# A change to a kernel

A Trainium2 kernel in Tile for eight cores. Each change is traced through the code before it is run; then its result is given, and at the end why.

## The inputs

From the reference program:

~~~python
D_MODEL = 2048
BATCH = 1
SEQ = 256
DEPTH = 1
CHUNK = 64
N_META = 16
N_HEADS = 32
N_KV_HEADS = 8
HEAD_DIM = 64
GQA_GROUP = N_HEADS // N_KV_HEADS
WINDOW = 128
WINDOW_CHUNKS = WINDOW // CHUNK
N_BUCKETS = 32
MAX_DISTANCE = 128
SSD_EXPAND = 2
D_INNER = SSD_EXPAND * D_MODEL
SSD_HEAD_DIM = 64
SSD_HEADS = D_INNER // SSD_HEAD_DIM
SSD_GROUPS = 8
HEADS_PER_GROUP = SSD_HEADS // SSD_GROUPS
D_STATE = 128
CONV_WIDTH = 4
D_FF = 4 * D_MODEL
LN_EPS = 1e-5
RMS_EPS = 1e-5
ALPHA = (2 * DEPTH) ** 0.25
BETA = (8 * DEPTH) ** -0.25
NEG_INF = -1e30
Q_DIM = N_HEADS * HEAD_DIM
KV_DIM = N_KV_HEADS * HEAD_DIM
BC_DIM = SSD_GROUPS * D_STATE
XBC_DIM = D_INNER + 2 * BC_DIM
SPLIT_SIZES = (D_MODEL, D_MODEL, Q_DIM, KV_DIM, KV_DIM, D_INNER, XBC_DIM, SSD_HEADS)
SPLIT_POINTS = [int(v) for v in np.cumsum(SPLIT_SIZES)[:-1]]
IN_DIM = int(sum(SPLIT_SIZES))
V_START = SPLIT_POINTS[3]
V_END = SPLIT_POINTS[4]
kernel_name = "hybrid_swa_sink_ssd_sqrelu_deepnorm_meta"
~~~

The reference program's inputs, by name, type and shape, before any split over the cores:

~~~text
x: bfloat16 [1, 256, 2048]
meta_tokens: bfloat16 [16, 2048]
rel_bias: bfloat16 [32, 32]
ln_in_g: bfloat16 [2048]
ln_in_b: bfloat16 [2048]
w_in: bfloat16 [1, 2048, 17472]
b_in: bfloat16 [1, 17472]
conv_w: bfloat16 [1, 4, 6144]
conv_b: bfloat16 [1, 6144]
dt_bias: bfloat16 [1, 64]
a_log: bfloat16 [1, 64]
d_skip: bfloat16 [1, 64]
ssd_norm_w: bfloat16 [1, 4096]
attn_sinks: bfloat16 [1, 32]
w_attn_br: bfloat16 [1, 2048, 2048]
w_ssd_br: bfloat16 [1, 4096, 2048]
w_out: bfloat16 [1, 2048, 2048]
ln1_g: bfloat16 [1, 2048]
ln1_b: bfloat16 [1, 2048]
w_up: bfloat16 [1, 2048, 8192]
w_down: bfloat16 [1, 8192, 2048]
ln2_g: bfloat16 [1, 2048]
ln2_b: bfloat16 [1, 2048]
~~~

## The kernel

This version passes the check below. Parts that the changes do not touch are left out, as marked.

~~~python
import math
import numpy as np
import ml_dtypes
from concourse import mybir
import concourse.bass as bass
BF = mybir.dt.bfloat16
F32 = mybir.dt.float32
ACT = mybir.ActivationFunctionType
ALU = mybir.AluOpType
AX = mybir.AxisListType
A8 = ("core_a", "core_b", "hbm")
RG = [list(range(8))]
NT = 272
ALPHA = 2.0 ** 0.25
EPS = 1e-5
SYNC = mybir.DependencyInfo(mybir.DependencyClass.Sync, mybir.DependencyReason.DATA)
def input_shard_spec():
    return {
        "rel_bias": (None, A8),
        "dt_bias": (None, A8),
        "a_log": (None, A8),
        "d_skip": (None, A8),
# ... lines 23 to 30 left out
def _bucket(rel):
    n = abs(rel)
    base = 16 if rel > 0 else 0
    if n < 8:
        return base + n
    nf = np.float32(max(n, 1))
    v = np.log(nf / np.float32(8)) / np.float32(math.log(128 / 8)) * np.float32(8)
    return base + min(8 + int(v), 15)
# ... lines 39 to 55 left out
def kernel(tc, ins, outs):
    nc = tc.nc
    V, S, G, T, SP = nc.vector, nc.scalar, nc.gpsimd, nc.tensor, nc.sync
    c_id, c_bf, c_blk, c_oh = _consts(nc)
    fscr = nc.dram_tensor("f_scratch", (4, 336), BF)
    pid = SP.partition_id()
    ds = bass.ds
    out_d = outs[0][0] if len(outs[0].shape) == 3 else outs[0]
    with tc.sbuf_pool(name="sb", bufs=1) as sb, \
         tc.sbuf_pool(name="wk", bufs=2) as wk, \
         tc.psum_pool(name="pm", bufs=4) as pm, \
         tc.psum_pool(name="pt", bufs=2) as pt, \
         tc.psum_pool(name="pss", bufs=2) as pss, \
         tc.manual_schedule(engines={mybir.EngineType.PE, mybir.EngineType.Pool, mybir.EngineType.DVE,
                                       mybir.EngineType.Activation}):
        def st(name, shape, dt=BF, tag=None):
            return sb.tile(list(shape), dt, name=name, tag=tag or name)
        def s2(shape, dt=F32, name="s2"):
            n = 512 if dt == F32 else 1024
            t_ = wk.tile([128, n], dt, name=name + ("f" if dt == F32 else "b"), tag="s2", bufs=6)
            if len(shape) == 2:
                return t_[:, :shape[1]]
            return t_[:, :shape[1] * shape[2]].rearrange("p (a b) -> p a b", a=shape[1])
        def mm(name="mm"):
            return pm.tile([128, 512], F32, name=name, tag="mm")
        def ssp(name="ssp"):
            return pss.tile([128, 512], F32, name=name, tag="ssp")
        def trp(shape, name="tr"):
            return pt.tile(list(shape), BF, name=name, tag="tr")
        vec = lambda k: ins[k][:] if len(ins[k].shape) == 1 else ins[k][0]
        x_in = ins["x"][0] if len(ins["x"].shape) == 3 else ins["x"]
        xab = st("xab", [128, 2, 2048], BF, "xab")
        xm = st("xm8", [128, 256])
        ident_t = st("ident", [128, 128])
        rows, rows2 = st("rows", [64, 128]), st("rows2", [32, 128])
        V.memset(rows[:], 0.0)
        V.memset(rows2[:], 0.0)
        pos, cur = {}, [0, 0]
        def put(name, n, eng, src, view=None):
            k = int(name in ("bq", "bg0", "bg1", "nw", "sink", "dsk", "g1", "b1"))
            a = cur[k]
            pos[name] = a + 64 * k
            dst = (rows, rows2)[k][a:a + n, :]
            eng.dma_start(out=view(dst) if view else dst, in_=src)
            cur[k] = a + n
        r16 = lambda k: vec(k).rearrange("(a b) -> a b", b=128)
        S.dma_start(out=xm[:], in_=ins["meta_tokens"].rearrange("t (a f) -> (t a) f", a=8))
        for i, eng in ((0, SP), (1, S)):
            for c in range(2):
                eng.dma_start(out=xab[:, i, c * 1024:(c + 1) * 1024], in_=x_in[i * 128:i * 128 + 128, c * 1024:(c + 1) * 1024])
        G.dma_start(out=ident_t[:], in_=c_id[:, :])
        blk = st("blk", [128, 128], F32)
        G.dma_start(out=blk[:], in_=c_blk[:, :])
# ... lines 109 to 117 left out
        def wload(dst, src, depth=3):
            i = SP.dma_start(out=dst, in_=src)
            if len(chain) >= depth:
                tc.add_manual_dep(i.ins, chain[-depth].ins.name, SYNC, reason="bound the weight queue")
            chain.append(i)
# ... lines 123 to 125 left out
        def small(k=2):
            for _ in range(k):
                if smalls:
                    smalls.pop(0)()
        def sput(name, n, src):
            smalls.append(lambda: put(name, n, SP, src))
        cwr = st("cwr", [6, 4, 128], BF, "xdtm")
# ... lines 133 to 139 left out
        def bk():
            a = cur[0]
            pos["bk"] = a
            for i in range(2):
                SP.dma_start(out=rows[a:a + 1, i * 64:i * 64 + 64], in_=bi[ds(pid * 64 + 6144, 64)].unsqueeze(0))
            cur[0] += 1
# ... lines 146 to 158 left out
        rev, gt_b, le_b = (cbf[:, i * 128:(i + 1) * 128] for i in range(3))
        w_x = st("w_x", [128, 16, 512], BF, "W0")
        w_vdt = st("w_vdt", [128, 16, 72])
        def load_x(i):
            c, k = i // 2 * 256, i % 2 * 8
            wload(w_x[:, k:k + 8, c:c + 256], wi[:, k:k + 8, ds(pid * 512 + 11264 + c, 256)])
# ... lines 165 to 199 left out
        w_u, w_d = [], []
# ... lines 201 to 211 left out
        G.dma_start(out=oh[:], in_=c_oh[:, :])
        rb = st("rb", [32, 4])
        G.dma_start(out=rb[:], in_=ins["rel_bias"][:, :])
        dta_in = st("dta_in", [128, 16])
        G.dma_start(out=dta_in[:, 0:8], in_=ins["dt_bias"][0].unsqueeze(0).broadcast_to([128, 8]))
        G.dma_start(out=dta_in[:, 8:16], in_=ins["a_log"][0].unsqueeze(0).broadcast_to([128, 8]))
        ones_b = s2([128, 512], BF, name="ones")
        V.memset(ones_b[:], 1.0)
        nhalf = st("nhalf", [128, 1], F32)
        V.memset(nhalf[:], -0.5)
        def warm_up(n):
            p = ssp("warm")
            for i in range(n):
                T.matmul(p[:], lhsT=ones_b[:, :128], rhs=ones_b[:, :512], start=True, stop=True)
# ... lines 226 to 228 left out
        hT = st("hT", [128, 16, NT])
        tok = {"m": (xm, 16, 0), "a": (xab[:, 0], 128, 16), "b": (xab[:, 1], 128, 144)}
        rst = st("rst", [128, 3], F32)
        sms = st("sms", [128, 8], F32)
        mv = st("mva", [128, 2], F32)
        bs = st("bsa", [128, 4, 6], F32)
        mst_ = st("mstat", [128, 12], F32)
# ... lines 236 to 240 left out
        def weave(big, small, first=0, every=4):
            small = list(small)
            for i, f in enumerate(big):
                f()
                if small and i >= first and (i - first) % every == every - 1:
                    small.pop(0)()
            for f in small:
                f()
        def group(out, lhs, rhs, n=16):
            return [lambda kt=kt: T.matmul(out, lhsT=lhs(kt), rhs=rhs(kt), start=kt == 0, stop=kt == n - 1, skip_group_check=True)
                    for kt in range(n)]
        def bn(i):
            V.bn_stats(bs[:, i], xa[:, i * 512:(i + 1) * 512])
        warm_up(7)
        bn(0)
        V.bn_stats(mst_[:, 0:6], xm[:])
        V.bn_aggr(mst_[:, 6:8], mst_[:, 0:6])
        V.scalar_tensor_tensor(mst_[:, 7:8], mst_[:, 6:7], mst_[:, 6:7], mst_[:, 7:8], ALU.mult, ALU.add)
        p = ssp("pmean")
        T.matmul(p[:, :2], lhsT=blk[:], rhs=mst_[:, 6:8], start=True, stop=True)
        S.copy(mst_[:, 8:10], p[:, 0:2])
        G.tensor_tensor(mst_[:, 10:11], mst_[:, 8:9], mst_[:, 8:9], ALU.mult)
        G.tensor_tensor(mst_[:, 10:11], mst_[:, 9:10], mst_[:, 10:11], ALU.subtract)
        G.tensor_scalar(mst_[:, 10:11], mst_[:, 10:11], 0.0, EPS, ALU.max, ALU.add)
        G.tensor_tensor(rst[:, 0:1], mst_[:, 10:11], nhalf[:], ALU.pow)
        bn(1)
        bn(2)
        bn(3)
        V.bn_aggr(mv[:], bs[:].rearrange("p a b -> p (a b)"))
        V.tensor_scalar(rst[:, 1:2], mv[:, 1:2], EPS, None, ALU.add)
        G.tensor_tensor(rst[:, 1:2], rst[:, 1:2], nhalf[:], ALU.pow)
        warm_up(4)
        p = trp([128, 32])
        T.transpose(p[:], rows[0:32, :], ident[:32, :32])
        S.activation(j1[:, h0_], xb[:, h0_], ACT.Square, accum_out=sms[:, 0:1])
        S.copy(lcol[:], p[:])
        S.activation(j1[:, h1_], xb[:, h1_], ACT.Square, accum_out=sms[:, 1:2])
        V.tensor_scalar(j2[:, h0_], xb[:, h0_], 1.0, 0.0, ALU.mult, ALU.add, accum_out=sms[:, 2:3])
        V.tensor_scalar(xm[:], xm[:], mst_[:, 8:9], rst[:, 0:1], ALU.subtract, ALU.mult)
        for hs in (h0_, h1_):
            V.tensor_scalar(xa[:, hs], xa[:, hs], mv[:, 0:1], rst[:, 1:2], ALU.subtract, ALU.mult)
        V.tensor_scalar(j2[:, h1_], xb[:, h1_], 1.0, 0.0, ALU.mult, ALU.add, accum_out=sms[:, 3:4])
        warm_up(3)
        p = trp([128, 2, 128])
        for i in range(2):
            T.transpose(p[:, i], xm[:, i * 128:(i + 1) * 128], ident)
        hmt = s2([128, 2, 128], BF, name="hmt")
        S.copy(hmt, p[:])
        hm = hT[:].rearrange("p (a b) t -> p a b t", b=2)[:, :, :, 0:16]
        l2 = lcol[:].rearrange("p (k a b) -> p k a b", k=2, b=2)
        src = hmt.rearrange("p i (t a) -> p a i t", a=8)
        G.tensor_tensor(hm, src, l2[:, 0].unsqueeze(3).broadcast_to([128, 8, 2, 16]), ALU.mult)
        G.tensor_tensor(hm, hm, l2[:, 1].unsqueeze(3).broadcast_to([128, 8, 2, 16]), ALU.add)
        pf = ssp("pf")
        T.matmul(pf[:4, :336], lhsT=rb[:], rhs=oh[:], start=True, stop=True)
        fsb = st("fsb", [4, 336])
        warm_up(3)
        col = st("col", [128, 96], F32)
        c1 = lambda nm, i=0: col[:, pos[nm] + i:pos[nm] + i + 1]
        trq = {}
        def tr4(half, g):
            p = trq[half, g] = trp([128, 4, 128])[:] if g < 2 else \
                pm.tile([128, 1024], BF, name="trm", tag="mm")[:, :512].rearrange("p (a b) -> p a b", a=4)
            for i in range(4):
                kt = g * 4 + i
                T.transpose(p[:, i], xab[:, half, kt * 128:(kt + 1) * 128], ident)
        def ev(half, kt):
            p, g_, b_ = trq[half, kt // 4][:, kt % 4], lcol[:, kt:kt + 1], lcol[:, 16 + kt:17 + kt]
            dst = hT[:, kt, 16 + half * 128:144 + half * 128]
            if kt // 4 % 2 == 0:
                V.tensor_scalar(dst, p, g_, b_, ALU.mult, ALU.add)
            else:
                S.activation(dst, p, ACT.Identity, bias=b_, scale=g_)
        px = [None] * 4
        def px_part(half, k0, k1):
            ts = (slice(0, 144), slice(144, NT))[half]
            for kt in range(k0, k1):
                for j in range(2):
                    T.matmul(px[j][:, ts], lhsT=w_x[:, kt, j * 128:(j + 1) * 128], rhs=hT[:, kt, ts], start=kt == 0,
                             stop=kt == 15, skip_group_check=True)
        def xproj(j):
            p = px[j] = mm("px")
            return group(p[:, :NT], lambda kt: w_x[:, kt, j * 128:(j + 1) * 128], lambda kt: hT[:, kt])
        for g in range(4):
            tr4(0, g)
        V.tensor_tensor(sms[:, 2:3], sms[:, 2:3], sms[:, 3:4], ALU.add)
        ev(0, 0)
        V.scalar_tensor_tensor(sms[:, 4:5], sms[:, 2:3], -1.0 / 2048, sms[:, 2:3], ALU.mult, ALU.mult)
        V.tensor_tensor(sms[:, 0:1], sms[:, 0:1], sms[:, 1:2], ALU.add)
        ev(0, 1)
        V.tensor_scalar(sms[:, 4:5], sms[:, 4:5], sms[:, 0:1], 1.0 / 2048, ALU.add, ALU.mult)
        ev(0, 2)
        V.tensor_scalar(rst[:, 2:3], sms[:, 4:5], 0.0, EPS, ALU.max, ALU.add)
        G.tensor_tensor(rst[:, 2:3], rst[:, 2:3], nhalf[:], ALU.pow)
        ev(0, 3)
        V.tensor_scalar(sms[:, 5:6], sms[:, 2:3], 1.0 / 2048, None, ALU.mult)
        for kt in (8, 9, 4, 5, 6, 7, 12, 13, 14, 15):
            ev(0, kt)
        for hs in (h0_, h1_):
            V.tensor_scalar(xb[:, hs], xb[:, hs], sms[:, 5:6], rst[:, 2:3], ALU.subtract, ALU.mult)
        for kt in (10, 11):
            ev(0, kt)
        S.copy(fsb[:], pf[:4, :336])
        for j in range(2):
            px[j] = mm("px")
        px_part(0, 0, 8)
        tr4(1, 0)
        tr4(1, 1)
        px_part(0, 8, 16)
        tr4(1, 2)
        tr4(1, 3)
        for kt in range(16):
            ev(1, kt)
        px_part(1, 0, 16)
        for q_ in qb:
            G.memset(q_[:], 0.0)
        G.dma_start(out=fscr[:, :], in_=fsb[:])
        put("nw", 4, G, ins["ssd_norm_w"][0].rearrange("(a b) -> a b", b=128))
        for nm, n in (("sink", 2), ("dsk", 4)):
            src = ins["attn_sinks" if nm == "sink" else "d_skip"][0].rearrange("(a b) -> a b", b=2)
            put(nm, n, G, src.unsqueeze(2).broadcast_to([n, 2, 64]), lambda d: d.rearrange("a (b c) -> a b c", c=64))
        assert cur[0] <= 64 and cur[1] <= 32, cur
        tts = []
        for pr in range(2):
            tt = st(f"tt{pr}", [128, 272], BF)
            for h in range(2):
                G.dma_start(out=tt[h * 64:(h + 1) * 64],
                            in_=bass.AP(tensor=fscr, offset=(pr * 2 + h) * 336, ap=[[1, 64], [1, 272]]))
            tts.append(tt)
        gpid = G.partition_id()
        own = {}
        for nm in ("ln_in_g", "ln_in_b", "ln1_g", "ln1_b", "ln2_g", "ln2_b"):
            own[nm] = st("own" + nm, [128, 256])
            G.dma_start(out=own[nm][:], in_=vec(nm)[ds(gpid * 256, 256)].unsqueeze(0).broadcast_to([128, 256]))
        tabs = []
        for pr in range(2):
            tt, tb = tts[pr], st(f"tb{pr}", [128, 4, 144])
            G.memset(tb[:, 0, 64:128], -1e30)
            G.tensor_copy(tb[:, 0, 0:64], tt[:, 208:272])
            G.tensor_copy(tb[:, 1, 0:128], tt[:, 144:272])
# ... lines 381 to 402 left out
        def conv(j, p):
            xp = xps[:, j]
            S.activation(xp[:, 3:3 + NT], p[:, :NT], ACT.Identity, bias=c1("bx", j) if j < 4 else c1("bbc", j - 4))
            S.activation(cv[:, j], xp[:, 0:NT], ACT.Identity, bias=hcb[:, j:j + 1], scale=hcw[:, 0, j:j + 1])
            for tp in range(1, 4):
                V.scalar_tensor_tensor(cv[:, j], xp[:, tp:tp + NT], hcw[:, tp, j:j + 1], cv[:, j], ALU.mult, ALU.add)
        def silu(j0, n):
            t_ = th[:, j0 % 4:j0 % 4 + n]
            S.activation(t_, cv[:, j0:j0 + n], ACT.Tanh)
            V.scalar_tensor_tensor(xT[:, j0:j0 + n], t_, 1.0, cv[:, j0:j0 + n], ALU.add, ALU.mult)
# ... lines 413 to 419 left out
        V.memset(dtr[:], 0.0)
        for i, key in enumerate(("m", "a", "b")):
            n = tok[key][1]
            V.tensor_tensor(dtr[:n, i * 8:i * 8 + 8], pv[:n, i * 72 + 64:i * 72 + 72], bvd[:n, 64:72], ALU.add)
        dtr3 = dtr[:].rearrange("p (a b) -> p a b", a=3)
        V.tensor_tensor(dtr3, dtr3, dta_in[:, 0:8].unsqueeze(1).broadcast_to([128, 3, 8]), ALU.add)
        e1 = st("e1", [128, 24], F32)
        V.scalar_tensor_tensor(e1[:], dtr[:], -1.0, dtr[:], ALU.mult, ALU.max)
        S.activation(e1[:], e1[:], ACT.Exp, scale=-1.0)
        aexp = st("aexp", [128, 8], F32)
# ... lines 430 to 432 left out
        for j in (2, 3):
            for f in xproj(j):
                f()
            conv(j, px[j])
            if j == 2:
                dt = st("dt", [128, 3, 8], F32)
                V.scalar_tensor_tensor(dt[:].rearrange("p a b -> p (a b)"), dtr[:], 0.0, e1[:], ALU.max, ALU.add)
                da = st("da", [128, 3, 8], F32)
                V.scalar_tensor_tensor(da[:], dt[:], -1.0, aexp[:].unsqueeze(1).broadcast_to([128, 3, 8]), ALU.mult, ALU.mult)
                dah = st("dah", [128, 3, 8])
                dal = st("dal", [128, 3, 8])
                V.tensor_copy(dah[:], da[:])
                V.tensor_tensor(dal[:], da[:], dah[:], ALU.subtract)
                silu(0, 2)
        for i, key in enumerate(("m", "a", "b")):
            n = tok[key][1]
            v = vr[key] = st("v" + key, [128, 128])
            V.tensor_tensor(v[:n].rearrange("p (a b) -> p a b", a=2),
                            pv[:n, i * 72:i * 72 + 64].unsqueeze(1).broadcast_to([n, 2, 64]),
                            bvd[:n, 0:64].unsqueeze(1).broadcast_to([n, 2, 64]), ALU.add)
        p = trp([128, 32])
        T.transpose(p[:], rows2[:], ident[:32, :32])
# ... lines 455 to 457 left out
        hbg = st("hbg", [128, 4], F32)
        for i in range(2):
            V.tensor_scalar(hbg[:, 2 * i:2 * i + 2], col[:, pos[f"bg{i}"]:pos[f"bg{i}"] + 2], 0.5, None, ALU.mult)
        silu(2, 2)
        seg = {}
        for i, key in ((1, "a"), (2, "b")):
            for nm, src, eng in (("h", dah, G), ("l", dal, G)):
                r = s2([128, 8, 128], BF, name="seg")
                eng.tensor_tensor(r[:], le_b.unsqueeze(1).broadcast_to([128, 8, 128]),
                                  src[:, i].unsqueeze(2).broadcast_to([128, 8, 128]), ALU.mult)
                seg[nm, key] = r
        vmid = st("vmid", [128, 128])
        G.tensor_copy(vmid[0:64], vr["b"][0:64])
        G.tensor_copy(vmid[64:128], vr["a"][64:128])
        Ld = {}
        ea = st("ea", [128, 3, 2, 8], F32)
        em = st("em", [128, 8], F32)
        def ed(key, q):
            return em[:16] if key == "m" else ea[:, q, int(key == "b")]
        def decay_m():
            p = ssp("pdec")
            for q, src in enumerate((dah, dal)):
                T.matmul(p[:16, :8], lhsT=gt_b[:16, :16], rhs=src[:16, 0], start=q == 0, stop=q == 1)
            S.activation(em[:16], p[:16, :8], ACT.Exp)
        def decay_ab():
            p = ssp("pdec")
            for k, w in enumerate((le_b, gt_b, ones_bf[:])):
                for q, src in enumerate((dah, dal)):
                    T.matmul(p[:, k * 16:k * 16 + 16], lhsT=w, rhs=src[:, 1:3].rearrange("p a b -> p (a b)"), start=q == 0, stop=q == 1)
            S.activation(ea[:].rearrange("p a b c -> p (a b c)"), p[:, 0:48], ACT.Exp)
        def segsum(key, hh):
            if hh == 0:
                Ld[key] = st("L" + key, [128, 8, 128])
            p = ssp("pseg")
            for q, nm in enumerate(("h", "l")):
                T.matmul(p[:], lhsT=gt_b, rhs=seg[nm, key][:, hh * 4:hh * 4 + 4].rearrange("p a b -> p (a b)"),
                         start=q == 0, stop=q == 1)
            S.activation(Ld[key][:, hh * 4:hh * 4 + 4].rearrange("p a b -> p (a b)"), p[:], ACT.Exp)
        def cb(key):
            off = tok[key][2]
            p = ssp("pg")
            T.matmul(p[:, :128], lhsT=xT[:, 4, off:off + 128], rhs=xT[:, 5, off:off + 128], start=True, stop=True)
            gm = wk.tile([128, 128], BF, name="gm")
            V.tensor_tensor(gm[:], p[:, :128], le_b, ALU.mult)
            V.tensor_tensor(Ld[key][:], Ld[key][:], gm[:].unsqueeze(1).broadcast_to([128, 8, 128]), ALU.mult)
        brow, xdt, xdec = {}, {}, {}
        def b_rows(key):
            _, n, off = tok[key]
            p = trp([128, 128])
            T.transpose(p[:n, :], xT[:, 4, off:off + n], ident)
            b_ = brow[key] = st("brow" + key, [128, 128])
            V.tensor_copy(b_[:n], p[:n])
        def x_rows(i, key):
            _, n, off = tok[key]
            p = trp([128, 4, 128])
            for j in range(4):
                T.transpose(p[:n, j], xT[:, j, off:off + n], ident)
            xd = xdt[key] = st("xdt" + key, [128, 8, 64])
            V.tensor_tensor(xd[:n], p[:n].rearrange("p a (b c) -> p (a b) c", c=64),
                            dt[:n, i].unsqueeze(2).broadcast_to([n, 8, 64]), ALU.mult)
            if key != "b":
                xe = xdec[key] = st("xdec" + key, [128, 8, 64])
                G.tensor_tensor(xe[:n], xd[:n], ed(key, 1).unsqueeze(2).broadcast_to([n, 8, 64]), ALU.mult)
        for j in (5, 4):
            p = mm("pbc")
# ... lines 523 to 532 left out
        ck = lambda c: kd[:, 16 + 64 * c:16 + 64 * c + 64]
        G.tensor_copy(kc[:, 0:2, 0:128], kd[:, 16:144].unsqueeze(1).broadcast_to([128, 2, 128]))
        G.tensor_copy(kc[:, 2, 0:64], ck(2))
        G.tensor_copy(kc[:, 2, 64:128], ck(1))
        G.tensor_copy(kc[:, 3, 0:128], kd[:, 144:272])
        G.tensor_copy(kc[:, :, 128:144], kd[:, 0:16].unsqueeze(1).broadcast_to([128, 4, 16]))
        sm = [lambda: segsum("a", 0), lambda: x_rows(0, "m"), lambda: segsum("a", 1), lambda: x_rows(1, "a"),
              lambda: segsum("b", 0), lambda: b_rows("m"), lambda: b_rows("a"), lambda: cb("a"), lambda: segsum("b", 1), lambda: x_rows(2, "b")]
        for pr in range(2):
            p = mm("pq")
            weave(group(p[:, :256], lambda kt: w_q[:, kt, pr * 128:(pr + 1) * 128], lambda kt: hT[:, kt, 16:NT]),
                  (sm[:4], sm[4:])[pr], 2, (4, 2)[pr])
            for h in range(2):
                S.activation(qb[pr][h * 64:(h + 1) * 64, :, h, :], p[h * 64:(h + 1) * 64, :256].rearrange("p (a b) -> p a b", a=4),
                             ACT.Identity, bias=hbq[h * 64:(h + 1) * 64, pr:pr + 1], scale=0.125)
        dsk = st("dskd", [128, 4, 128])
        G.tensor_tensor(dsk[:], ident.unsqueeze(1).broadcast_to([128, 4, 128]),
                        col[:, pos["dsk"]:pos["dsk"] + 4].unsqueeze(2).broadcast_to([128, 4, 128]), ALU.mult)
        hres = []
        for half in range(2):
            r = st(f"hres{half}", [128, 256], F32)
            G.tensor_tensor(r[:], xab[:, half, ds(gpid * 256, 256)], own["ln_in_g"][:], ALU.mult)
            G.tensor_tensor(r[:], r[:], own["ln_in_b"][:], ALU.add)
            G.tensor_scalar(r[:], r[:], ALPHA, None, ALU.mult)
            hres.append(r)
        mx = st("mx", [128, 8], F32)
        nm_ = st("nm", [128, 8], F32)
        den = st("den", [128, 8], F32)
        es = st("es", [128, 8], F32)
        pb = st("pb", [128, 8, 144])
        def scores(cp, pr):
            u0 = cp * 4 + pr * 2
            us = slice(u0, u0 + 2)
            sc = mm("sc") if cp == 0 else ssp("sc")
            sc3 = sc[:, :288].rearrange("p (a b) -> p a b", a=2)
            T.matmul(sc[:, :288], lhsT=rev, rhs=tabs[pr][:, 2 * cp:2 * cp + 2].rearrange("p a b -> p (a b)"),
                     start=True, stop=False, skip_group_check=True)
            for c2 in range(2):
                c = 2 * cp + c2
                T.matmul(sc[:, c2 * 144:c2 * 144 + 144], lhsT=qb[pr][:, c].rearrange("p a b -> p (a b)"), rhs=kc[:, c],
                         start=False, stop=True, skip_group_check=True)
            V.tensor_reduce(mx[:, us], sc3, AX.X, ALU.max)
            V.tensor_scalar(nm_[:, us], mx[:, us], c1("sink", pr), -1.0, ALU.max, ALU.mult)
            for c2 in range(2):
                u = u0 + c2
                S.activation(pb[:, u], sc3[:, c2], ACT.Exp, bias=nm_[:, u:u + 1], accum_out=den[:, u:u + 1])
            S.activation(es[:, us], nm_[:, us], ACT.Exp, bias=c1("sink", pr))
        def scale_p(cp):
            us = slice(cp * 4, cp * 4 + 4)
            V.tensor_tensor(den[:, us], den[:, us], es[:, us], ALU.add)
            V.reciprocal(den[:, us], den[:, us])
            for u in range(cp * 4, cp * 4 + 4):
                V.tensor_scalar(pb[:, u], pb[:, u], den[:, u:u + 1], None, ALU.mult)
        sz, zp = {}, {}
        def zproj(key):
            off = tok[key][2]
            p = zp[key] = mm("pz")
            return [lambda kt=kt: T.matmul(p[:], lhsT=hT[:, kt, off:off + 128], rhs=w_z[:, kt], start=kt == 0, stop=kt == 15,
                                        skip_group_check=True) for kt in range(16)]
        def zgate(key):
            zb = s2([128, 512], name="zb")
            V.tensor_tensor(zb, zp[key][:], bz[:], ALU.add)
            th = s2([128, 512], name="zt")
            S.activation(th, zb, ACT.Tanh, scale=0.5)
            s = sz[key] = st("sz" + key, [128, 512])
            V.scalar_tensor_tensor(s[:], th, 1.0, zb, ALU.add, ALU.mult)
        H = {}
        h0 = st("h0", [128, 512], F32)
        def state_a():
            p = ssp("ph")
            T.matmul(p[:], lhsT=brow["m"][:16], rhs=xdec["m"][:16].rearrange("p a b -> p (a b)"), start=True, stop=True)
            H["a"] = st("ha", [128, 512])
            V.tensor_copy(H["a"][:], p[:])
            V.tensor_tensor(h0[:].rearrange("p (a b) -> p a b", a=8), p[:].rearrange("p (a b) -> p a b", a=8),
                            ed("a", 2).unsqueeze(2).broadcast_to([128, 8, 64]), ALU.mult)
        def state_b():
            p = ssp("ph")
            T.matmul(p[:], lhsT=brow["a"][:], rhs=xdec["a"][:].rearrange("p a b -> p (a b)"), start=True, stop=True)
            H["b"] = st("hb", [128, 512])
            V.tensor_tensor(H["b"][:], h0[:], p[:], ALU.add)
# ... lines 613 to 620 left out
        with tc.collective(replica_groups=RG, sems=10,
                           shared_outs=[oall[:], gall[0][:], gall[1][:], mall[:], pall[:], s1[:]]) as cc:
            left = list(cc.sems)
            def gather(dst, src, pattern):
                sem = left.pop(0)
                inc = cc.remote_dma_broadcast_einops(dst, src, remote_sem=sem, repeat=pattern)
                cc.wait_inc(sem, inc, acquire=[dst])
            ptb, ptm = {}, {}
            def attn_t(cp):
                tp = trp([128, 4, 128])
                tm = pm.tile([128, 1024], BF, name="trm", tag="mm")[:16, :512].rearrange("p (a b) -> p a b", a=4)
                for u in range(4):
                    T.transpose(tm[:, u], pb[:, cp * 4 + u, 128:144], ident)
                for u in range(4):
                    T.transpose(tp[:, u], pb[:, cp * 4 + u, 0:128], ident)
                ptb[cp] = wk.tile([128, 4, 128], BF, name="ptb")
                ptm[cp] = st(f"ptm{cp}", [16, 4, 128], BF, "ptm")
                S.copy(ptm[cp][:], tm)
                V.tensor_copy(ptb[cp][:], tp[:])
# ... lines 640 to 671 left out
            def y_norm(key):
                y = yt[key]
                V.tensor_tensor(y, y, sz[key][:], ALU.mult)
                sq = s2([128, 512], name="sq")
                ss = wk.tile([128, 1], F32, name="ss")
                S.activation(sq, y, ACT.Square, accum_out=ss[:])
                G.tensor_scalar(ss[:], ss[:], 1.0 / 512, 4 * EPS, ALU.mult, ALU.add)
                G.tensor_tensor(ss[:], ss[:], nhalf[:, 0:1], ALU.pow)
                ssr[key] = ss
            def y_scale(key):
                g_ = gr[key] = wk.tile([128, 512], BF, name="gr")
                S.mul(g_[:], yt[key], ssr[key][:])
            def y_t(key, half):
                p = trp([128, 4, 128])
                for j in range(4):
                    T.transpose(p[:, j], gr[key][:, j * 128:(j + 1) * 128], ident)
                gT = st(f"gT{half}", [128, 4, 128])
                V.tensor_tensor(gT[:], p[:], col[:, pos["nw"]:pos["nw"] + 4].unsqueeze(2).broadcast_to([128, 4, 128]), ALU.mult)
                gather(gall[half][:], gT[:], "R p a f -> S p R a f")
            gth = {}
            def gates(half, i, small=(), first=0, every=8):
                p = mm("pgate")
                ts = slice(16 + half * 128, 144 + half * 128)
                big = []
                for cj in range(2):
                    big += group(p[:, cj * 128:cj * 128 + 128], lambda kt, cj=cj: w_g[i][:, kt, cj * 128:(cj + 1) * 128],
                                 lambda kt: hT[:, kt, ts])
                weave(big, small, first, every)
                g_ = gth[half, i] = st(f"gth{half}{i}", [128, 2, 128], F32)
                for cj in range(2):
                    S.activation(g_[:, cj], p[:, cj * 128:cj * 128 + 128], ACT.Tanh, bias=hbg[:, 2 * i + cj:2 * i + cj + 1], scale=0.5)
            t1 = {}
            def br_attn(half, small=(), first=0, every=8):
                p = mm("pa")
                big = []
                for cj in range(2):
                    big += group(p[:, cj * 128:cj * 128 + 128], lambda kt, cj=cj: w_a[:, kt, cj * 128:cj * 128 + 128],
                                 lambda kt: oall[:, half, kt // 2, kt % 2])
                weave(big, small, first, every)
                t_ = t1[half] = st(f"t1{half}", [128, 256], F32, ("ha", "hb")[half])
                V.scalar_tensor_tensor(t_[:], gth[half, 0][:].rearrange("p a b -> p (a b)"), 1.0, p[:, :256], ALU.add, ALU.mult)
            def br_ssd(half, small=(), every=8):
                mixT = st(f"mixT{half}", [128, 2, 128])
                for cj in range(2):
                    p = mm("ps")
                    weave(group(p[:, cj * 128:cj * 128 + 128], lambda kt: w_s[kt // 16][:, kt % 16, cj * 128:cj * 128 + 128],
                                lambda kt: gall[half][:, kt // 4, kt % 4], 32), () if cj else small, 0, every)
                    t2 = s2([128, 128], name="t2")
                    V.scalar_tensor_tensor(t2, gth[half, 1][:, cj], 1.0, p[:, cj * 128:cj * 128 + 128], ALU.add, ALU.mult)
                    V.tensor_tensor(mixT[:, cj], t1[half][:, cj * 128:cj * 128 + 128], t2, ALU.add)
                gather(mall[:, half], mixT[:], "R p a f -> S p R a f")
            weave(zproj("b"), [lambda: (attn_t(0), zgate("a")), lambda: attn_o(0), lambda: y_mm("a"), lambda: (attn_t(1), y_norm("a"), cb("b")), lambda: attn_o(1)],
                  1, 3)
            zgate("b")
            y_scale("a")
            gates(0, 0, [lambda: y_mm("b"), lambda: y_norm("b"), lambda: y_t("a", 0)], 0, 6)
            gates(1, 0)
            y_scale("b")
            br_attn(0)
            gates(0, 1, [lambda: y_t("b", 1)], 0, 8)
            def ln_stats(pre, gsum, g, name):
                bs = st("bs" + name, [128, 6], F32)
                V.bn_stats(bs[:], pre)
                gather(gsum, bs[:], "R p f -> S p R f")
                V.tensor_tensor(pre, pre, g, ALU.mult)
            def ln_apply(pre, gsum, g, b, out, name):
                mv = st("mv" + name, [128, 4], F32)
                V.bn_aggr(mv[:, 0:2], gsum.rearrange("p a b -> p (a b)"))
                V.tensor_scalar(mv[:, 2:3], mv[:, 1:2], EPS, None, ALU.add)
                G.tensor_tensor(mv[:, 2:3], mv[:, 2:3], nhalf[:], ALU.pow)
                V.tensor_scalar(mv[:, 3:4], mv[:, 0:1], -1.0, None, ALU.mult)
                V.scalar_tensor_tensor(pre, g, mv[:, 3:4], pre, ALU.mult, ALU.add)
                V.scalar_tensor_tensor(out, pre, mv[:, 2:3], b, ALU.mult, ALU.add)
            pre_, preb, h1a, mst, rs2, dgs = {}, {}, {}, {}, {}, {}
            preT = []
            for half in range(2):
                t_ = st(f"preT{half}", [128, 2, 130])
                for i, nm in enumerate(("g1", "b1")):
                    G.tensor_copy(t_[:, :, 128 + i], col[:, pos[nm]:pos[nm] + 2])
                preT.append(t_)
            def w_out(half):
                p = mm("po")
                for kt in range(16):
                    T.matmul(p[:, :256], lhsT=mall[:, half, kt // 2, kt % 2], rhs=w_o[:, kt], start=kt == 0, stop=kt == 15)
                preb[half] = st(f"preb{half}", [128, 256], BF, f"oT{half}")
                V.scalar_tensor_tensor(preb[half][:], p[:, :256], 0.5, hres[half][:], ALU.mult, ALU.add)
                pre = pre_[half] = st(f"pre{half}", [128, 256], F32, ("xdta", "xdtb")[half])
                V.scalar_tensor_tensor(pre[:], p[:, :256], 0.5, hres[half][:], ALU.mult, ALU.add)
                bs = st(f"bsl1{half}", [128, 6], F32)
                V.bn_stats(bs[:], pre[:])
                gather(s1[:, half], bs[:], "R p f -> S p R f")
            def pre_t(half):
                p = trp([128, 2, 128])
                for cj in range(2):
                    T.transpose(p[:, cj], preb[half][:, cj * 128:(cj + 1) * 128], ident)
                S.activation(preT[half][:, 0, 0:128], p[:, 0], ACT.Identity, scale=c1("g1", 0))
                V.tensor_scalar(preT[half][:, 1, 0:128], p[:, 1], c1("g1", 1), None, ALU.mult)
                gather(pall[:, half], preT[half][:], "R p a f -> S p R a f")
            def ln1(half):
                mv = st(f"mvl1{half}", [128, 6], F32)
                V.bn_aggr(mv[:, 0:2], s1[:, half].rearrange("p a b -> p (a b)"))
                V.tensor_scalar(mv[:, 2:3], mv[:, 1:2], EPS, None, ALU.add)
                G.tensor_tensor(mv[:, 3:4], mv[:, 2:3], nhalf[:], ALU.pow)
                V.tensor_scalar(mv[:, 5:6], mv[:, 0:1], -1.0, None, ALU.mult)
                dg = wk.tile([128, 2, 128], BF, name="dg")
                V.tensor_scalar(dg[:, 0], ident, mv[:, 5:6], None, ALU.mult)
                V.tensor_scalar(dg[:, 1], ident, mv[:, 2:3], mv[:, 3:4], ALU.mult, ALU.mult)
                rs2[half], dgs[half] = mv, dg
            def ln1_bc(half):
                dg = dgs[half]
                p = ssp("pms")
                T.matmul(p[:, :256], lhsT=ones_bf[:], rhs=dg[:].rearrange("p a b -> p (a b)"), start=True, stop=True)
                mst[half] = st(f"mst{half}", [128, 256], F32, f"gth{half}0")
                S.copy(mst[half][:], p[:, :256])
            def resid(half):
                mv, pre = rs2[half], pre_[half]
                V.tensor_tensor(mv[:, 4:5], mv[:, 3:4], mv[:, 3:4], ALU.mult)
                h = h1a[half] = st(f"h1a{half}", [128, 256], F32, f"hres{half}")
                V.tensor_scalar(pre[:], pre[:], mv[:, 0:1], mv[:, 3:4], ALU.subtract, ALU.mult)
                G.tensor_tensor(pre[:], pre[:], own["ln1_g"][:], ALU.mult)
                G.tensor_tensor(pre[:], pre[:], own["ln1_b"][:], ALU.add)
                G.tensor_scalar(h[:], pre[:], ALPHA, None, ALU.mult)
            u2t = st("u2", [128, 2, 8, 128], BF, "xm")
            u2 = [u2t[:, i] for i in range(2)]
            gb = st("gbw", [128, 8, 2], F32)
            def up(half, j0, j1, small=(), first=0, every=8):
                n = 130 if half == 0 else 128
                for j in range(j0, j1, 2):
                    p = mm("pu")
                    big = []
                    for jj in (0, 1):
                        big += group(p[:, jj * 130:jj * 130 + n],
                                     lambda kt, jj=jj: w_u[kt // 8][:, kt % 8, (j + jj) * 128:(j + jj + 1) * 128],
                                     lambda kt: pall[:, half, kt // 2, kt % 2, 0:n])
                    weave(big, small if j == j0 else (), first, every)
                    if half == 0:
                        S.copy(gb[:, j:j + 2], p[:, 0:260].rearrange("p (a b) -> p a b", a=2)[:, :, 128:130])
                    r = s2([128, 2, 128], name="r")
                    for jj in (0, 1):
                        q = p[:, jj * 130:jj * 130 + 128]
                        V.scalar_tensor_tensor(r[:, jj], mst[half][:, 0:128], gb[:, j + jj, 0:1], q, ALU.mult, ALU.add)
                        V.scalar_tensor_tensor(r[:, jj], mst[half][:, 128:256], gb[:, j + jj, 1:2], r[:, jj], ALU.mult, ALU.add)
                    V.scalar_tensor_tensor(u2[half][:, j:j + 2], r, 0.0, r, ALU.max, ALU.mult)
            br_ssd(0)
            br_attn(1)
            gates(1, 1)
            w_out(0)
            br_ssd(1, [lambda: pre_t(0)], 10)
            ln1(0)
            up(0, 0, 4, [lambda: ln1_bc(0)], 0, 24)
            w_out(1)
            up(0, 4, 6, [lambda: pre_t(1)], 0, 12)
            ln1(1)
            up(0, 6, 8)
        uall = [[st(f"uall{h}{i}", [128, 8, 4, 128], BF, t_) for i, t_ in enumerate(tags)]
                for h, tags in enumerate((("G0", "G1"), ("oall", "mall")))]
        fall = st("fall", [128, 2, 8, 256], BF, "WB")
        s2l = st("s2l", [128, 2, 8, 6], F32)
        with tc.collective(replica_groups=RG, sems=11, stream="ffn",
                           shared_outs=[uall[0][0][:], uall[0][1][:], uall[1][0][:], uall[1][1][:], fall[:], s2l[:]]) as cc:
            left = list(cc.sems)
            for i in range(2):
                gather(uall[0][i][:], u2[0][:, 4 * i:4 * i + 4], "R p a f -> S p R a f")
            resid(0)
            for i in range(2):
                up(1, 4 * i, 4 * i + 4, () if i else [lambda: ln1_bc(1)], 0, 16)
                gather(uall[1][i][:], u2[1][:, 4 * i:4 * i + 4], "R p a f -> S p R a f")
            def down(half):
                p = mm("pd")
                order = [(i, r, j) for i in range(2) for r in range(8) for j in range(4)]
                for n, (i, r, j) in enumerate(order):
                    kt = r * 8 + i * 4 + j
                    T.matmul(p[:, :256], lhsT=uall[half][i][:, r, j], rhs=w_d[kt // 16][:, kt % 16], start=n == 0, stop=n == 63)
                fin = st(f"fin{half}", [128, 256], F32, ("xdtm", "xdecm")[half])
                V.scalar_tensor_tensor(fin[:], p[:, :256], rs2[half][:, 4:5], h1a[half][:], ALU.mult, ALU.add)
                ln_stats(fin[:], s2l[:, half], own["ln2_g"][:], f"l2{half}")
                fo = st(f"fo{half}", [128, 256])
                ln_apply(fin[:], s2l[:, half], own["ln2_g"][:], own["ln2_b"][:], fo[:], f"l2{half}")
                n = 128 if half == 0 else 32
                for t0 in range(0, 128, n):
                    gather(fall[t0:t0 + n, half], fo[t0:t0 + n], "R p f -> S p R f")
                for t0 in range(0, 128, n):
                    (SP, S)[t0 // 32 % 2].dma_start(out=out_d[half * 128 + t0:half * 128 + t0 + n, :],
                                 in_=fall[t0:t0 + n, half].rearrange("p a b -> p (a b)"))
            resid(1)
            down(0)
            down(1)
~~~

## The check

Each version is built for the chip and then run in the instruction-level simulator with its race detector on. The run must end, and the outputs must be finite and agree with the reference within bounds. A version can fail by a data race, a semaphore race, a deadlock, NaN or inf, wrong values, a read of memory that it has not written, or a refusal by the build. The simulator fills memory that was never written with NaN and refuses most reads of bytes that still belong to an earlier tile. Tile gives a tile its slot at its first write; tiles of one tag take their slots in the order in which the code first writes them, while other ready work may be reordered; a deadlock over slots is found when the kernel is built. The race detector takes semaphore waits and drains, with what follows from them, as order. Queue order serves between TensorE's matmuls and transposes, except in the row-tile case below; on another engine it does not order a compute instruction's write after an earlier compute instruction's read, whatever the distance. It also counts as data races, when nothing orders them, two engines on one PSUM bank and 32-partition quadrant, reads included; two matmuls from different row tiles of one tiling mode into one bank and quadrant; and two Pool instructions in which different Q7 cores both read or both write the same 16 partitions, the cores being counted from each operand's start partition. A wait on an engine's compute instruction covers its earlier compute instructions. Most reads of SBUF or PSUM bytes last written under another tensor's name are refused, padding included.

## Change 1, to the kernel above

~~~diff
--- before.py
+++ after.py
@@ -5,6 +5,7 @@
 import concourse.bass as bass
 BF = mybir.dt.bfloat16
 F32 = mybir.dt.float32
+F16 = mybir.dt.float16
 ACT = mybir.ActivationFunctionType
 ALU = mybir.AluOpType
 AX = mybir.AxisListType
@@ -72,7 +73,7 @@
             return sb.tile(list(shape), dt, name=name, tag=tag or name)
         def s2(shape, dt=F32, name="s2"):
             n = 512 if dt == F32 else 1024
-            t_ = wk.tile([128, n], dt, name=name + ("f" if dt == F32 else "b"), tag="s2", bufs=6)
+            t_ = wk.tile([128, n], dt, name=name + {F32: "f", BF: "b", F16: "h"}[dt], tag="s2", bufs=6)
             if len(shape) == 2:
                 return t_[:, :shape[1]]
             return t_[:, :shape[1] * shape[2]].rearrange("p (a b) -> p a b", a=shape[1])
@@ -267,18 +268,18 @@
         bn(2)
         bn(3)
         V.bn_aggr(mv[:], bs[:].rearrange("p a b -> p (a b)"))
-        V.tensor_scalar(rst[:, 1:2], mv[:, 1:2], EPS, None, ALU.add)
-        G.tensor_tensor(rst[:, 1:2], rst[:, 1:2], nhalf[:], ALU.pow)
+        G.tensor_scalar(rst[:, 1:2], mv[:, 1:2], EPS, -0.5, ALU.add, ALU.pow)
         warm_up(4)
         p = trp([128, 32])
         T.transpose(p[:], rows[0:32, :], ident[:32, :32])
         S.activation(j1[:, h0_], xb[:, h0_], ACT.Square, accum_out=sms[:, 0:1])
         S.copy(lcol[:], p[:])
         S.activation(j1[:, h1_], xb[:, h1_], ACT.Square, accum_out=sms[:, 1:2])
+        V.tensor_scalar(xm[:], xm[:], mst_[:, 8:9], rst[:, 0:1], ALU.subtract, ALU.mult)
         V.tensor_scalar(j2[:, h0_], xb[:, h0_], 1.0, 0.0, ALU.mult, ALU.add, accum_out=sms[:, 2:3])
-        V.tensor_scalar(xm[:], xm[:], mst_[:, 8:9], rst[:, 0:1], ALU.subtract, ALU.mult)
         for hs in (h0_, h1_):
             V.tensor_scalar(xa[:, hs], xa[:, hs], mv[:, 0:1], rst[:, 1:2], ALU.subtract, ALU.mult)
+        V.tensor_tensor(sms[:, 0:1], sms[:, 0:1], sms[:, 1:2], ALU.add)
         V.tensor_scalar(j2[:, h1_], xb[:, h1_], 1.0, 0.0, ALU.mult, ALU.add, accum_out=sms[:, 3:4])
         warm_up(3)
         p = trp([128, 2, 128])
@@ -294,7 +295,6 @@
         pf = ssp("pf")
         T.matmul(pf[:4, :336], lhsT=rb[:], rhs=oh[:], start=True, stop=True)
         fsb = st("fsb", [4, 336])
-        warm_up(3)
         col = st("col", [128, 96], F32)
         c1 = lambda nm, i=0: col[:, pos[nm] + i:pos[nm] + i + 1]
         trq = {}
@@ -314,31 +314,26 @@
         px = [None] * 4
         def px_part(half, k0, k1):
             ts = (slice(0, 144), slice(144, NT))[half]
-            for kt in range(k0, k1):
+            for kt in ((4, 5, 6, 7, 0, 1, 2, 3), (12, 13, 14, 15, 8, 9, 10, 11))[k0 // 8]:
                 for j in range(2):
-                    T.matmul(px[j][:, ts], lhsT=w_x[:, kt, j * 128:(j + 1) * 128], rhs=hT[:, kt, ts], start=kt == 0,
-                             stop=kt == 15, skip_group_check=True)
+                    T.matmul(px[j][:, ts], lhsT=w_x[:, kt, j * 128:(j + 1) * 128], rhs=hT[:, kt, ts], start=kt == 4,
+                             stop=kt == 11, skip_group_check=True)
         def xproj(j):
             p = px[j] = mm("px")
             return group(p[:, :NT], lambda kt: w_x[:, kt, j * 128:(j + 1) * 128], lambda kt: hT[:, kt])
         for g in range(4):
             tr4(0, g)
         V.tensor_tensor(sms[:, 2:3], sms[:, 2:3], sms[:, 3:4], ALU.add)
-        ev(0, 0)
         V.scalar_tensor_tensor(sms[:, 4:5], sms[:, 2:3], -1.0 / 2048, sms[:, 2:3], ALU.mult, ALU.mult)
-        V.tensor_tensor(sms[:, 0:1], sms[:, 0:1], sms[:, 1:2], ALU.add)
-        ev(0, 1)
+        V.tensor_scalar(sms[:, 5:6], sms[:, 2:3], 1.0 / 2048, None, ALU.mult)
         V.tensor_scalar(sms[:, 4:5], sms[:, 4:5], sms[:, 0:1], 1.0 / 2048, ALU.add, ALU.mult)
-        ev(0, 2)
         V.tensor_scalar(rst[:, 2:3], sms[:, 4:5], 0.0, EPS, ALU.max, ALU.add)
         G.tensor_tensor(rst[:, 2:3], rst[:, 2:3], nhalf[:], ALU.pow)
-        ev(0, 3)
-        V.tensor_scalar(sms[:, 5:6], sms[:, 2:3], 1.0 / 2048, None, ALU.mult)
-        for kt in (8, 9, 4, 5, 6, 7, 12, 13, 14, 15):
+        for kt in (0, 1, 2, 4, 5, 6, 7, 12, 13, 14, 15):
             ev(0, kt)
         for hs in (h0_, h1_):
             V.tensor_scalar(xb[:, hs], xb[:, hs], sms[:, 5:6], rst[:, 2:3], ALU.subtract, ALU.mult)
-        for kt in (10, 11):
+        for kt in (3, 8, 9, 10, 11):
             ev(0, kt)
         S.copy(fsb[:], pf[:4, :336])
         for j in range(2):
@@ -351,7 +346,8 @@
         tr4(1, 3)
         for kt in range(16):
             ev(1, kt)
-        px_part(1, 0, 16)
+        px_part(1, 0, 8)
+        px_part(1, 8, 16)
         for q_ in qb:
             G.memset(q_[:], 0.0)
         G.dma_start(out=fscr[:, :], in_=fsb[:])
@@ -369,9 +365,11 @@
             tts.append(tt)
         gpid = G.partition_id()
         own = {}
-        for nm in ("ln_in_g", "ln_in_b", "ln1_g", "ln1_b", "ln2_g", "ln2_b"):
-            own[nm] = st("own" + nm, [128, 256])
-            G.dma_start(out=own[nm][:], in_=vec(nm)[ds(gpid * 256, 256)].unsqueeze(0).broadcast_to([128, 256]))
+        def load_own(*names):
+            for nm in names:
+                own[nm] = st("own" + nm, [128, 256])
+                G.dma_start(out=own[nm][:], in_=vec(nm)[ds(gpid * 256, 256)].unsqueeze(0).broadcast_to([128, 256]))
+        load_own("ln_in_g", "ln_in_b")
         tabs = []
         for pr in range(2):
             tt, tb = tts[pr], st(f"tb{pr}", [128, 4, 144])
@@ -441,6 +439,10 @@
                 V.scalar_tensor_tensor(da[:], dt[:], -1.0, aexp[:].unsqueeze(1).broadcast_to([128, 3, 8]), ALU.mult, ALU.mult)
                 dah = st("dah", [128, 3, 8])
                 dal = st("dal", [128, 3, 8])
+                daf = st("daf", [128, 3, 8], F16)
+                gt_h = st("gt_h", [128, 128], F16)
+                V.tensor_scalar(daf[:], da[:], -60000.0, None, ALU.max)
+                V.tensor_copy(gt_h[:], gt_b)
                 V.tensor_copy(dah[:], da[:])
                 V.tensor_tensor(dal[:], da[:], dah[:], ALU.subtract)
                 silu(0, 2)
@@ -461,11 +463,9 @@
         silu(2, 2)
         seg = {}
         for i, key in ((1, "a"), (2, "b")):
-            for nm, src, eng in (("h", dah, G), ("l", dal, G)):
-                r = s2([128, 8, 128], BF, name="seg")
-                eng.tensor_tensor(r[:], le_b.unsqueeze(1).broadcast_to([128, 8, 128]),
-                                  src[:, i].unsqueeze(2).broadcast_to([128, 8, 128]), ALU.mult)
-                seg[nm, key] = r
+            r = seg[key] = s2([128, 8, 128], F16, name="seg")
+            G.tensor_tensor(r[:], le_b.unsqueeze(1).broadcast_to([128, 8, 128]),
+                            daf[:, i].unsqueeze(2).broadcast_to([128, 8, 128]), ALU.mult)
         vmid = st("vmid", [128, 128])
         G.tensor_copy(vmid[0:64], vr["b"][0:64])
         G.tensor_copy(vmid[64:128], vr["a"][64:128])
@@ -489,9 +489,7 @@
             if hh == 0:
                 Ld[key] = st("L" + key, [128, 8, 128])
             p = ssp("pseg")
-            for q, nm in enumerate(("h", "l")):
-                T.matmul(p[:], lhsT=gt_b, rhs=seg[nm, key][:, hh * 4:hh * 4 + 4].rearrange("p a b -> p (a b)"),
-                         start=q == 0, stop=q == 1)
+            T.matmul(p[:], lhsT=gt_h[:], rhs=seg[key][:, hh * 4:hh * 4 + 4].rearrange("p a b -> p (a b)"), start=True, stop=True)
             S.activation(Ld[key][:, hh * 4:hh * 4 + 4].rearrange("p a b -> p (a b)"), p[:], ACT.Exp)
         def cb(key):
             off = tok[key][2]
@@ -555,6 +553,7 @@
             G.tensor_tensor(r[:], r[:], own["ln_in_b"][:], ALU.add)
             G.tensor_scalar(r[:], r[:], ALPHA, None, ALU.mult)
             hres.append(r)
+        load_own("ln1_g", "ln1_b", "ln2_g", "ln2_b")
         mx = st("mx", [128, 8], F32)
         nm_ = st("nm", [128, 8], F32)
         den = st("den", [128, 8], F32)
@@ -729,16 +728,10 @@
             y_scale("b")
             br_attn(0)
             gates(0, 1, [lambda: y_t("b", 1)], 0, 8)
-            def ln_stats(pre, gsum, g, name):
-                bs = st("bs" + name, [128, 6], F32)
-                V.bn_stats(bs[:], pre)
-                gather(gsum, bs[:], "R p f -> S p R f")
-                V.tensor_tensor(pre, pre, g, ALU.mult)
             def ln_apply(pre, gsum, g, b, out, name):
                 mv = st("mv" + name, [128, 4], F32)
                 V.bn_aggr(mv[:, 0:2], gsum.rearrange("p a b -> p (a b)"))
-                V.tensor_scalar(mv[:, 2:3], mv[:, 1:2], EPS, None, ALU.add)
-                G.tensor_tensor(mv[:, 2:3], mv[:, 2:3], nhalf[:], ALU.pow)
+                G.tensor_scalar(mv[:, 2:3], mv[:, 1:2], EPS, -0.5, ALU.add, ALU.pow)
                 V.tensor_scalar(mv[:, 3:4], mv[:, 0:1], -1.0, None, ALU.mult)
                 V.scalar_tensor_tensor(pre, g, mv[:, 3:4], pre, ALU.mult, ALU.add)
                 V.scalar_tensor_tensor(out, pre, mv[:, 2:3], b, ALU.mult, ALU.add)
@@ -770,8 +763,8 @@
             def ln1(half):
                 mv = st(f"mvl1{half}", [128, 6], F32)
                 V.bn_aggr(mv[:, 0:2], s1[:, half].rearrange("p a b -> p (a b)"))
+                G.tensor_scalar(mv[:, 3:4], mv[:, 1:2], EPS, -0.5, ALU.add, ALU.pow)
                 V.tensor_scalar(mv[:, 2:3], mv[:, 1:2], EPS, None, ALU.add)
-                G.tensor_tensor(mv[:, 3:4], mv[:, 2:3], nhalf[:], ALU.pow)
                 V.tensor_scalar(mv[:, 5:6], mv[:, 0:1], -1.0, None, ALU.mult)
                 dg = wk.tile([128, 2, 128], BF, name="dg")
                 V.tensor_scalar(dg[:, 0], ident, mv[:, 5:6], None, ALU.mult)
@@ -818,7 +811,7 @@
             w_out(0)
             br_ssd(1, [lambda: pre_t(0)], 10)
             ln1(0)
-            up(0, 0, 4, [lambda: ln1_bc(0)], 0, 24)
+            up(0, 0, 4, [lambda: ln1_bc(0)], 0, 32)
             w_out(1)
             up(0, 4, 6, [lambda: pre_t(1)], 0, 12)
             ln1(1)
@@ -826,9 +819,9 @@
         uall = [[st(f"uall{h}{i}", [128, 8, 4, 128], BF, t_) for i, t_ in enumerate(tags)]
                 for h, tags in enumerate((("G0", "G1"), ("oall", "mall")))]
         fall = st("fall", [128, 2, 8, 256], BF, "WB")
-        s2l = st("s2l", [128, 2, 8, 6], F32)
+        s2l = [st(f"s2l{i}", [128, 8, 6 * i + 6], F32) for i in range(2)]
         with tc.collective(replica_groups=RG, sems=11, stream="ffn",
-                           shared_outs=[uall[0][0][:], uall[0][1][:], uall[1][0][:], uall[1][1][:], fall[:], s2l[:]]) as cc:
+                           shared_outs=[uall[0][0][:], uall[0][1][:], uall[1][0][:], uall[1][1][:], fall[:], s2l[0][:], s2l[1][:]]) as cc:
             left = list(cc.sems)
             for i in range(2):
                 gather(uall[0][i][:], u2[0][:, 4 * i:4 * i + 4], "R p a f -> S p R a f")
@@ -837,16 +830,24 @@
                 up(1, 4 * i, 4 * i + 4, () if i else [lambda: ln1_bc(1)], 0, 16)
                 gather(uall[1][i][:], u2[1][:, 4 * i:4 * i + 4], "R p a f -> S p R a f")
             def down(half):
-                p = mm("pd")
+                n = 1 + half
+                w = 256 // n
                 order = [(i, r, j) for i in range(2) for r in range(8) for j in range(4)]
-                for n, (i, r, j) in enumerate(order):
-                    kt = r * 8 + i * 4 + j
-                    T.matmul(p[:, :256], lhsT=uall[half][i][:, r, j], rhs=w_d[kt // 16][:, kt % 16], start=n == 0, stop=n == 63)
                 fin = st(f"fin{half}", [128, 256], F32, ("xdtm", "xdecm")[half])
-                V.scalar_tensor_tensor(fin[:], p[:, :256], rs2[half][:, 4:5], h1a[half][:], ALU.mult, ALU.add)
-                ln_stats(fin[:], s2l[:, half], own["ln2_g"][:], f"l2{half}")
+                bs = st(f"bsl2{half}", [128, 6 * n], F32)
+                for c in range(n):
+                    p = mm("pd")
+                    cs = slice(c * w, c * w + w)
+                    for k, (i, r, j) in enumerate(order):
+                        kt = r * 8 + i * 4 + j
+                        T.matmul(p[:, :w], lhsT=uall[half][i][:, r, j], rhs=w_d[kt // 16][:, kt % 16, cs], start=k == 0, stop=k == 63)
+                    V.scalar_tensor_tensor(fin[:, cs], p[:, :w], rs2[half][:, 4:5], h1a[half][:, cs], ALU.mult, ALU.add)
+                    V.bn_stats(bs[:, 6 * c:6 * c + 6], fin[:, cs])
+                    if c == n - 1:
+                        gather(s2l[half][:], bs[:], "R p f -> S p R f")
+                    V.tensor_tensor(fin[:, cs], fin[:, cs], own["ln2_g"][:, cs], ALU.mult)
                 fo = st(f"fo{half}", [128, 256])
-                ln_apply(fin[:], s2l[:, half], own["ln2_g"][:], own["ln2_b"][:], fo[:], f"l2{half}")
+                ln_apply(fin[:], s2l[half][:], own["ln2_g"][:], own["ln2_b"][:], fo[:], f"l2{half}")
                 n = 128 if half == 0 else 32
                 for t0 in range(0, 128, n):
                     gather(fall[t0:t0 + n, half], fo[t0:t0 + n], "R p f -> S p R f")
~~~

### Trace

1. Hunks in order.
 - `F16` is added; `s2` picks a name suffix from a three-key dict, with tag "s2" and six slots as before.
 - `rst[:, 1:2]` becomes one Pool `tensor_scalar`; the xm normalisation moves ahead of the first j2 sum; the `sms` 0+1 add moves up.
 - `warm_up(3)` after pf is dropped.
 - `px_part` walks kt in a new order with start at 4 and stop at 11; the statistics chain and the `ev` order change; `px_part(1, 0, 16)` is split.
 - The ln1 and ln2 `own` loads move to after hres.
 - `daf` and `gt_h` are fp16; seg becomes one tile per key; segsum becomes one matmul.
 - `ln_stats` goes; `ln_apply` and `ln1` use the Pool pow form.
 - `ln1_bc(0)` is woven with every=32.
 - `s2l` becomes two tiles, [128,8,6] and [128,8,12]; `down(1)` runs in two column halves.

2. s2 tile. With F16, `n = 512 if dt == F32 else 1024` gives 1024 elements of 2 bytes, which is 2048 bytes, the size of the other s2 tiles. seg asks for 8*128 = 1024, exactly full. Four seg tiles become two, so fewer slots are live under that tag. Does a later s2 user then wait on a reader that stands behind it? Each seg is read by two segsum matmuls, as before, and one fewer tile per key only moves reuse earlier in distance. No new cycle comes from this.

3. Pool pow. `G.tensor_scalar(rst[:, 1:2], mv[:, 1:2], EPS, -0.5, ALU.add, ALU.pow)` computes (var+EPS)^-0.5, the old value. Operands are SBUF fp32, so Pool's ban on PSUM is respected. The kernel already gives Pool a two-op `tensor_scalar` with immediates (`ALU.max, ALU.add`) and a `tensor_tensor` with pow. Whether pow with an immediate is accepted there, the Trainium skill does not say; this stays as a small build risk. Writer and reader: DVE's `bn_aggr` writes mv, Pool reads it, DVE reads rst later; Tile places the semaphores.

4. Statistics moves. Does `sms[:, 0:1] + sms[:, 1:2]` now read before its writers? Both ACT Square instructions with `accum_out` stand earlier in the code, so the dependency points back. Could DVE waiting there block ACT? ACT needs, for the second Square, only xb and the lcol copy ahead of it, and that needs the PE transpose of rows, which needs no DVE work after this point. PE's transpose of xm needs the DVE xm write, now ahead of the wait. No cycle.
 Then sms2 = s2+s3; sms4 = -(s2^2)/2048; sms5 = mean; sms4 = (sms4+sumsq)/2048; rst2 = (max+EPS)^-0.5. sms2 is final before sms5 reads it. Values hold.

5. `warm_up(3)` removal. It used one ssp tile that nothing read. pf keeps its bank until `S.copy(fsb[:], pf[:4, :336])`. No wait depended on the removed tile's contents.

6. `ev` order. First list 0,1,2,4,5,6,7,12..15, then 3,8,9,10,11: sixteen distinct kt. DVE takes 0..3 and 8..11, ACT the rest, so each tr tile still has a single reading engine. `tr4(1,0)` needs a tr slot; tr4(0,0)'s is free after ev(0,3). Is ev(0,3) behind something PE has yet to do? It follows the two xb normalisations on DVE, which need rst2 from Pool and not PE. `tr4(1,2)` and `tr4(1,3)` use the mm tag: two slots are tr4(0,2) and tr4(0,3), two are px[0], px[1]; the first two free after ev(0,8..11) and ev(0,12..15). No deadlock.

7. `px_part`. Half 0, k0=0: kt 4 (start), 5,6,7,0..3; k0=8: 12..15, 8..11, the last being kt 11 with stop. Index `k0 // 8` is 0 or 1. Sixteen kt per column range. The Trainium skill says a start matmul clears the written bits of the whole bank in the quadrants, not data. px[0] and px[1] are separate banks. Within one bank half 0 finishes entirely before half 1's start at kt 4, columns 144:272; half 0's data stays and nothing accumulates on it again. Half 1's first matmul overwrites, and the other fifteen add on set bits. Had the split call passed k0=0 alone, half would be lost; the code calls (1,0,8) and (1,8,16). Closed.

8. `load_own`. Tags are unique per name, so no slot waits. Readers of ln1 are in `resid`, of ln2 in `down`, both after the new call; hres reads only ln_in names. gpid is still used by hres just before. The left-out lines 381 to 402 are not seen to name `own`.

9. fp16 path. `daf` = max(da, -60000) lies inside the fp16 range, so no inf; 0 * -60000 is 0, so no NaN. `gt_h` is a copy of gt_b's 0/1 values. Both are written in the j==2 trip before segsum. Pool mixes bf16 le_b with fp16 daf; mixed inputs already occur in `xe` (bf16 with fp32), and the engine computes in fp32. Product of a 0/1 mask is exact in fp16. The matmul has both operands fp16, output fp32 in 512 columns, one bank, start and stop both true.
 Precision: fp16 has a relative rounding of 2^-11 at most; a segment sum of -5 errs by about 0.0024 at worst, so exp is off about 0.2 %, below the bf16 rounding of Ld. Large negative sums give zero anyway. dah and dal remain written and feed the decays.

10. `ln1`. Pool writes mv[:,3:4] from mv[:,1:2]; DVE writes mv[:,2:3] from the same column and 5:6 from 0:1. Written columns are disjoint; the shared read of `mv[:, 1:2]` in SBUF, by Pool and DVE, is harmless. dg column 1 still uses var+EPS times rstd.

11. every=32. up's first trip has big length 32; `(i - 0) % 32 == 31` at i=31 pops `ln1_bc(0)` after the last matmul. The DVE lines reading `mst[half]` come after weave, so the dict entry and the write exist.

12. `down`. half 0: n=1, w=256, one pass. half 1: w=128, cs 0:128 and 128:256, two "mm" tiles; k runs 0..63 with start at 0 and stop at 63. kt reaches 7*8+4+3 = 63, w_d[3][:,15]. bn_stats reads fin[:,cs] before the multiply by g, and the gather waits for c==1, when bs[:,0:12] is full. Do the sizes agree? bs [128,12] into s2l[1] [128,8,12]. bn_aggr flattens 96 = 16 records of six, each over 128 columns, equal counts, covering 2048. half 0: 48 = 8 records over 256. fin is written in full before `ln_apply` reads it whole.
 Semaphores: uall 2+2, s2l 2, fall 1+4 = 11, matching sems=11. Both s2l tiles are in `shared_outs`. The inner name n is reset after the loop and only k indexes matmuls.

13. Space: gt_h 256 bytes, daf 48, s2l from 384 to 576, bsl2 24 more: growth is small before padding; the total cannot be formed.

14. Weighing. No read before its write, no reopened group in a bank and no new slot cycle was found. The riskiest new accesses are the reordered accumulation, closed by `start=kt == 4` with `stop=kt == 11` over whole halves, and the split statistics, closed by `if c == n - 1` before the gather. The residual doubt is the builder's acceptance of Pool pow with an immediate and of fp16. A pass is forecast.

Verdict before the run: it passes the check (chance of passing: 85 in 100).

### Result

The version was refused by the build.

~~~text
AssertionError: tensor_scalar on nc.gpsimd: op0=add and op1=pow must each be one of bypass, add, subtract, mult, max, min, is_equal, is_gt, is_ge, is_le, is_lt, the Pool engine's TENSOR_SCALAR op set (neuron-cc: NCC_IXCG966 "Instruction engine check failed (Pool)"; a bit-vector op pair is a Vector-engine-only form there, NCC_IBIR766). not_equal and the bit-vector ops run on nc.vector.tensor_scalar; divide, pow, mod and abs_max on neither engine's tensor_scalar
~~~

## Why change 1 failed

Another version passed the same check. Against the failing version:

~~~diff
--- before.py
+++ after.py
@@ -268,7 +268,8 @@
         bn(2)
         bn(3)
         V.bn_aggr(mv[:], bs[:].rearrange("p a b -> p (a b)"))
-        G.tensor_scalar(rst[:, 1:2], mv[:, 1:2], EPS, -0.5, ALU.add, ALU.pow)
+        V.tensor_scalar(rst[:, 1:2], mv[:, 1:2], EPS, None, ALU.add)
+        G.tensor_tensor(rst[:, 1:2], rst[:, 1:2], nhalf[:], ALU.pow)
         warm_up(4)
         p = trp([128, 32])
         T.transpose(p[:], rows[0:32, :], ident[:32, :32])
@@ -731,7 +732,8 @@
             def ln_apply(pre, gsum, g, b, out, name):
                 mv = st("mv" + name, [128, 4], F32)
                 V.bn_aggr(mv[:, 0:2], gsum.rearrange("p a b -> p (a b)"))
-                G.tensor_scalar(mv[:, 2:3], mv[:, 1:2], EPS, -0.5, ALU.add, ALU.pow)
+                V.tensor_scalar(mv[:, 2:3], mv[:, 1:2], EPS, None, ALU.add)
+                G.tensor_tensor(mv[:, 2:3], mv[:, 2:3], nhalf[:], ALU.pow)
                 V.tensor_scalar(mv[:, 3:4], mv[:, 0:1], -1.0, None, ALU.mult)
                 V.scalar_tensor_tensor(pre, g, mv[:, 3:4], pre, ALU.mult, ALU.add)
                 V.scalar_tensor_tensor(out, pre, mv[:, 2:3], b, ALU.mult, ALU.add)
@@ -763,8 +765,8 @@
             def ln1(half):
                 mv = st(f"mvl1{half}", [128, 6], F32)
                 V.bn_aggr(mv[:, 0:2], s1[:, half].rearrange("p a b -> p (a b)"))
-                G.tensor_scalar(mv[:, 3:4], mv[:, 1:2], EPS, -0.5, ALU.add, ALU.pow)
                 V.tensor_scalar(mv[:, 2:3], mv[:, 1:2], EPS, None, ALU.add)
+                G.tensor_tensor(mv[:, 3:4], mv[:, 2:3], nhalf[:], ALU.pow)
                 V.tensor_scalar(mv[:, 5:6], mv[:, 0:1], -1.0, None, ALU.mult)
                 dg = wk.tile([128, 2, 128], BF, name="dg")
                 V.tensor_scalar(dg[:, 0], ident, mv[:, 5:6], None, ALU.mult)
~~~

The change puts a Pool `tensor_scalar` with `add` and `pow` in three places. For `rst` and in `ln_apply` it replaces two instructions; in `ln1` it replaces only the pow, and the Vector add into `mv[:, 2:3]` stays. One of them is `G.tensor_scalar(rst[:, 1:2], mv[:, 1:2], EPS, -0.5, ALU.add, ALU.pow)`; the same form stands in `ln_apply` and in `ln1`.

The rule that decides comes from the message. On `nc.gpsimd.tensor_scalar` each of op0 and op1 must be one of bypass, add, subtract, mult, max, min and five comparisons. `add` as op0 is in that set and `pow` as op1 is not, so the builder's assertion stops the build. The message adds that `pow` belongs to neither engine's `tensor_scalar`, so moving the line to DVE would not help. The message prints no line; the `rst` line is likely the first met, being first in code order.

The first two repair hunks restore the pair; the third, in `ln1`, restores the pow after the add that had stayed. `V.tensor_scalar(..., EPS, None, ALU.add)` does the add, and `G.tensor_tensor(..., nhalf[:], ALU.pow)` raises the sum to the power held in `nhalf`, which `V.memset(nhalf[:], -0.5)` fills. That cures the fault: the same (var + EPS)^-0.5 is computed with instructions the builder accepts, and the version passed the check. The rest of change 1, fp16 and the new `px_part` order included, stayed in it.

On a chip. The build refuses this version, so no program exists and nothing reaches a chip.

The trace in hindsight. Step 3 went wrong. It quoted the `rst` line, saw that the skill pages give no ruling on `pow` with an immediate, and left it as "a small build risk". It leaned on two neighbours: `tensor_scalar` with `ALU.max, ALU.add`, and `tensor_tensor` with pow. Neither shows `tensor_scalar` with `pow`.

The printed code carried a strong hint. Before the change, every power is a Pool `tensor_tensor` against `nhalf`, a tile kept to hold -0.5, even where the `tensor_scalar` directly before it, `EPS, None, ALU.add`, leaves its second op unused. That suggests the short form was unavailable; it does not prove it.

Step 10 took the same form in `ln1` as valid and checked only its operands. Step 14 named this doubt but still forecast a pass. The other steps' conclusions on accumulation order, split statistics, semaphore counts and fp16 are consistent with the later pass.

To carry over. When a change fuses an add and a power into one Pool `tensor_scalar`, check both ops against that instruction's own op set. A `pow` accepted in `tensor_tensor` says nothing about `tensor_scalar`, and a constant tile kept for the exponent hints that the fused form is refused.
